# A change to a kernel

A Trainium2 kernel in raw Bass. Each change is traced through the code before it is run; then its result is given, and at the end why.

## The inputs

From the reference program:

~~~python
D_MODEL = 1024
BATCH = 1
SEQ = 128
DEPTH = 1
DEC_BATCH = 1
DEC_SEQ = 512
PAST_LEN = 128
GRID_W = 64
N_FOURIER_GROUPS = 4
FOURIER_GROUP_DIM = 128
D_FOURIER = N_FOURIER_GROUPS * FOURIER_GROUP_DIM
RWKV_HEAD_DIM = 64
D_RWKV = D_MODEL
N_RWKV_HEADS = D_RWKV // RWKV_HEAD_DIM
LORA_W = 64
LORA_A = 64
LORA_G = 128
N_DIR = 2
SHORT_CONV = 3
GN_EPS = 64e-5
N_EXPERTS = 16
CAPACITY_FACTOR = 2
D_EXPERT = 2048
LN_EPS = 1e-5
DEEPNORM_ALPHA = (2.0 * DEPTH) ** 0.25
DEEPNORM_BETA = (8.0 * DEPTH) ** -0.25
IN_WIDTHS = (D_FOURIER, 3 * D_RWKV, N_DIR * LORA_W, N_DIR * LORA_A, LORA_G, D_MODEL, D_MODEL)
D_IN = sum(IN_WIDTHS)
SPLIT_POINTS = tuple(sum(IN_WIDTHS[:i + 1]) for i in range(len(IN_WIDTHS) - 1))
kernel_name = "fnet_rwkv7_ec_moe_diffusion_step"
_drawn_inputs = setup_inputs
def setup_inputs(seed: int = 0) -> dict:
    key = jax.random.key(seed)
    ks = iter(jax.random.split(key, 40))
    nrm = lambda shape, s: jax.random.normal(next(ks), shape, jnp.float32) * s
    D, R, H, N, E, L = D_MODEL, D_RWKV, N_RWKV_HEADS, RWKV_HEAD_DIM, N_EXPERTS, DEPTH
    conv_center = jnp.zeros((SHORT_CONV, 1), jnp.float32).at[SHORT_CONV // 2].set(1.0)
    return {
        "x_prompt": nrm((BATCH, SEQ, D), 1.0),
        "x_sample": nrm((DEC_BATCH, DEC_SEQ, D), 1.0),
        "state_fwd": nrm((DEC_BATCH, L, H, N, N), 0.5),
        "state_bwd": nrm((DEC_BATCH, L, H, N, N), 0.5),
        "c": nrm((DEC_BATCH, D), 1.0),
        "c_ctx": nrm((D,), 1.0),
        "w_ada": nrm((L, D, 6 * D), 0.5 * D ** -0.5),
        "b_ada": nrm((L, 6 * D), 0.02),
        "w_in": nrm((L, D, D_IN), D ** -0.5),
        "conv_w": conv_center + nrm((L, SHORT_CONV, 3 * R), 0.2),
        "w_decay0": jax.random.uniform(next(ks), (L, N_DIR, R), jnp.float32, -6.0, -1.0),
        "w_decay_up": nrm((L, N_DIR, LORA_W, R), 0.1 * LORA_W ** -0.5),
        "a0": nrm((L, N_DIR, R), 0.1),
        "a_up": nrm((L, N_DIR, LORA_A, R), 0.1 * LORA_A ** -0.5),
        "g_up": nrm((L, LORA_G, R), LORA_G ** -0.5),
        "k_k": 0.85 + nrm((L, R), 0.05),
        "k_a": 1.0 + nrm((L, R), 0.05),
        "r_k": nrm((L, H, N), 0.1),
        "gn_g": 1.0 + nrm((L, R), 0.05),
        "gn_b": nrm((L, R), 0.02),
        "w_fo": nrm((L, D_FOURIER, D), D_FOURIER ** -0.5),
        "w_ro": nrm((L, R, D), R ** -0.5),
        "w_out": nrm((L, D, D), DEEPNORM_BETA * D ** -0.5),
        "ln1_g": 1.0 + nrm((L, D), 0.05),
        "ln1_b": nrm((L, D), 0.02),
        "w_router": nrm((L, D, E), D ** -0.5),
        "w_e1": nrm((L, E, D, D_EXPERT), D ** -0.5),
        "w_e3": nrm((L, E, D, D_EXPERT), D ** -0.5),
        "w_e2": nrm((L, E, D_EXPERT, D), DEEPNORM_BETA * D_EXPERT ** -0.5),
        "ln2_g": 1.0 + nrm((L, D), 0.05),
        "ln2_b": nrm((L, D), 0.02),
    }
def setup_inputs(seed=0):
    import zlib
    import numpy as np
    out = dict(_drawn_inputs(seed))
    spreads = {}
    factors = {'state_fwd': 8.0,
     'state_bwd': 8.0,
     'w_decay_up': 7.616,
     'gn_g': 27.6,
     'gn_b': 64.0,
     'ln1_b': 2.833,
     'ln2_b': 2.772}
    for name, (base, spread) in spreads.items():
        noise = np.random.default_rng([zlib.crc32(name.encode()), seed]).standard_normal(out[name].shape)
        drawn = base * np.exp(spread * noise) if base else spread * noise
        out[name] = __import__('jax').numpy.asarray(drawn.astype(out[name].dtype))
    for name, factor in factors.items():
        out[name] = (out[name] * factor).astype(out[name].dtype)
    return out
~~~

## The kernel

This version passes the check below. Parts that the changes do not touch are left out, as marked.

~~~python
from contextlib import ExitStack
import numpy as np
import concourse.bass as bass
from concourse import mybir
F32, F32R, BF16 = mybir.dt.float32, mybir.dt.float32r, mybir.dt.bfloat16
ALU = mybir.AluOpType
ACT = mybir.ActivationFunctionType
P = 128
DM = 1024
KD = DM // P
LAT, CTX = 512, 128
TOK = LAT + CTX
NT = TOK // P
CT = NT - 1
HD = 64
# ... lines 16 to 18 left out
NE = 16
DE = 2048
CAP_L, CAP_C = 2 * LAT // NE, 2 * CTX // NE
CAP = CAP_L + CAP_C
FQ = 4
FW = DE // FQ
LEVELS = 7
DECAY = float(np.exp(-0.5))
ALPHA = float(2.0 ** 0.25)
# ... lines 28 to 57 left out
    c["iota_slot"] = np.tile(np.arange(1, CAP + 1, dtype=np.float32), (P, 1))
# ... lines 59 to 61 left out
def front_phase(nc, d, ident, x, hT, lora):
    CW, CP, NR = 256, 4, 6
    RW = CP * CW
    NL = 3 * P
    with ExitStack() as ctx:
        sb = lambda n, s: ctx.enter_context(nc.sbuf_tensor(n, s, F32))
        sem = lambda n: ctx.enter_context(nc.semaphore(n))
# ... lines 69 to 71 left out
        bias, mod = sb("b_ada_sb", [P, NR, CW]), sb("mod_sb", [P, NR, CW])
# ... lines 73 to 78 left out
        wide = [ctx.enter_context(nc.psum_tensor(f"ps_in{j}", [P, 1024], F32)) for j in range(4)]
# ... lines 80 to 83 left out
        s_mtr, s_mt, s_out = sem("s_modT_tr"), sem("s_modT"), sem("s_mod_out")
        s_w, s_dft = sem("s_w_first"), sem("s_dft")
        s_tr, s_ht = sem("s_x_tr"), [sem("s_hT_dve"), sem("s_hT_act")]
# ... lines 87 to 168 left out
            def turn_x(k):
                if k >= 3:
                    pe.wait_ge(s_ht[(k - 3) % 2], (k - 3) // 2 + 1)
                for t in range(NT):
                    if k == 0:
                        pe.wait_ge(s_x[t], 16)
                    last = pe.transpose(wide[k % 3][:, t * P:(t + 1) * P], x[:, t, k * P:(k + 1) * P], ident[:, :])
                last.then_inc(s_tr, 1)
# ... lines 177 to 257 left out
def scan_phase(nc, d, ident, hT, lora, spare):
    NG, NPROB = NT, 4
    ORDER = [0, 3, 1, 2, 4]
    POS = {g: n for n, g in enumerate(ORDER)}
    GROUPS, CHUNKS, BANKS = ((0, 2), (2, 4), (4, 5)), (slice(0, 4, 3), slice(1, 3, 1), slice(4, 5, 1)), ((0, 1), (2, 3), (4, 5))
# ... lines 263 to 267 left out
    HALVES = (slice(0, HD), slice(HD, P))
# ... lines 269 to 275 left out
    with ExitStack() as ctx:
        sb = lambda n, s, dt=F32: ctx.enter_context(nc.sbuf_tensor(n, s, dt))
        sem = lambda n: ctx.enter_context(nc.semaphore(n))
# ... lines 279 to 287 left out
        sg = [sb(f"sg{n}", [P, TOK]) for n in range(2)]
        rate = [sb(f"rate{n}", [P, TOK]) for n in range(2)]
        G, e1, e2 = sb("G_T", [P, TOK]), sb("e1_T", [P, TOK]), sb("e2_T", [P, TOK])
        AR = [[sb(f"AR{m}{n}", [P, NT, 2, P]) for n in range(2)] for m in range(2)]
        K = [sb(f"K{n}", [P, TOK]) for n in range(2)]
        B = [sb(f"B{n}", [P, TOK]) for n in range(2)]
# ... lines 294 to 298 left out
        TT, M = [spare[:, n * NG * NPROB * P:(n + 1) * NG * NPROB * P].rearrange("p (g q n) -> p g q n", g=NG, q=NPROB)
# ... lines 300 to 320 left out
        s_turn, s_kk, s_pe_turn = sem("s_turn"), sem("s_kk"), sem("s_pe_turn")
# ... lines 322 to 334 left out
        s_mu, s_yc, s_ysq, s_g, s_gs, s_var, s_vare, s_std, s_yg, s_ygo = (
            sem("s_mean_mm"), sem("s_y_centred"), sem("s_y_sq"), sem("s_g_mm"), sem("s_g_sb"), sem("s_var_mm"),
            sem("s_var_eps"), sem("s_std"), sem("s_yg"), sem("s_yg_out"))
        block = ctx.enter_context(nc.Block())
        rows = [("conv_w", 0, 0, 72), ("w_decay0", 1, 0, 16), ("a0", 1, 16, 16), ("k_k", 1, 32, 8), ("k_a", 1, 40, 8),
                ("r_k", 1, 48, 8), ("gn_g", 1, 56, 8), ("gn_b", 1, 64, 8)]
# ... lines 341 to 581 left out
        def _(pe):
# ... lines 583 to 710 left out
            def part(i, m, n, kind):
                at, k = i * 2 * NT + 2 * CHAIN.index(n), CHAIN.index(n) - 1
                for dr in range(2):
# ... lines 714 to 716 left out
                    if kind == "X":
                        if c != CT:
                            pe.wait_ge(s_sp, i * 2 * CT + 2 * n + dr + 1)
                        for h in range(2):
                            cs = slice(h * HD, (h + 1) * HD)
                            last = pe.matmul(X[:, cs], NRR[:, p0 + h, 0, :], Vt[m][:, c, cs], start=(c == CT or h == 0), stop=(c == CT),
                                             skip_group_check=True)
# ... lines 724 to 726 left out
                    if kind == "U":
                        pe.wait_ge(s_xs, at + dr + 1)
                        for h in range(2):
                            cs = slice(h * HD, (h + 1) * HD)
# ... lines 731 to 736 left out
            def output(m, c):
                Y = F[0][:, c * P:(c + 1) * P]
                for dr in range(2):
                    for h in range(2):
                        p, cs = NPROB * POS[c] + 2 * dr + h, slice(h * HD, (h + 1) * HD)
                        pe.matmul(Y[cs, :], U(dr, c)[:, cs], NRR[:, p, 2, :], start=(dr == 0), stop=False, skip_group_check=True)
                        last = pe.matmul(Y[cs, :], Vt[m][:, c, cs], NRR[:, p, 1, :], start=False, stop=(c == CT and dr == 1),
                                         skip_group_check=True)
                if c != CT:
                    for dr in range(2):
                        last = pe.matmul(Y, Sp(dr, c), AR[m][dr][:, c, 1, :], start=False, stop=(dr == 1), skip_group_check=True)
                return last
            def body(i, m, first, last):
# ... lines 750 to 789 left out
                for dr in range(2):
                    last_ = pe.transpose(bank(5)[:, dr * P:(dr + 1) * P], Sctx[dr][:, :], ident[:, :])
# ... lines 792 to 799 left out
        def _(v):
# ... lines 801 to 839 left out
            def operands(i, m, dr, which):
                for n in which:
                    e = (e1, e2)[(3 * dr + n) % 2]
                    v.wait_ge(s_e, 6 * i + 3 * dr + n + 1)
                    if n == 0:
                        ins = v.tensor_tensor(AR[m][dr][:, :, 1, :], chunks(r), chunks(e), ALU.mult)
                    elif n == 1:
                        ins = v.scalar_tensor_tensor(AR[m][dr][:, :, 0, :], chunks(kk), -1.0, chunks(e), ALU.mult, ALU.mult)
                    else:
                        v.tensor_tensor(K[dr][:, :], K[dr][:, :], e[:, :], ALU.mult)
                        ins = v.tensor_tensor(B[dr][:, :], rate[dr][:, :], e[:, :], ALU.mult)
# ... lines 851 to 853 left out
            def front(n, i, m):
                if n in (J_R, J_K, J_V):
# ... lines 856 to 865 left out
                    for c0, c1 in wide:
                        ins = v.scalar_tensor_tensor(dst[:, c0:c1 - 1], ps[:, c0 + 1:c1], cur[m][:, C_CONV2 + n:C_CONV2 + n + 1],
# ... lines 868 to 914 left out
            def masks(i, n):
                g = ORDER[n]
                for dr in range(2):
                    for h in range(2):
                        p = NPROB * n + 2 * dr + h
                        src = b_pair(p)
# ... lines 921 to 926 left out
            def state(i, m, n):
                for dr in range(2):
# ... lines 929 to 931 left out
                    for h in range(2):
                        hs = slice(h * HD, (h + 1) * HD)
                        src, e = b_chain(dr, c)[hs, 2 * P + h * HD:2 * P + (h + 1) * HD], eT[m][hs, dr, 0, c:c + 1]
                        if c == CT:
                            ins = v.tensor_scalar(Sctx[dr][hs, hs], src, e, None, ALU.mult)
# ... lines 937 to 943 left out
            def body(i, m, first, last):
# ... lines 945 to 950 left out
                for rd in range(TOP):
                    for b in range(NGR):
# ... lines 953 to 955 left out
                        if rd < TOP - 1:
                            v.wait_ge(s_dtt, i * NS + n + 1)
                            if rd < TOP - 2:
                                v.tensor_tensor(wide_of(TD, b), wide_of(TD, b), ps_of(b_z(b), b), ALU.add).then_inc(s_tt, 1)
                            else:
                                for hs in HALVES:
                                    ins = v.tensor_tensor(TT[hs, CHUNKS[b], :, hs], wide_of(TD, b)[hs], ps_of(b_z(b), b)[hs], ALU.add)
                                ins.then_inc(s_tt, 1)
                            v.wait_ge(s_dt, i * ND + n + 1)
                            v.tensor_tensor(wide_of(T, b), wide_of(T, b), ps_of(b_dt(b), b), ALU.add).then_inc(s_t, 1)
# ... lines 966 to 972 left out
def merge_phase(nc, d, ident, hT, x1, h2, affT, posT):
    G1, SH2, SC2 = 2 * DM, 3 * DM, 4 * DM
    with ExitStack() as ctx:
        sb = lambda n, s: ctx.enter_context(nc.sbuf_tensor(n, s, F32))
        sem = lambda n: ctx.enter_context(nc.semaphore(n))
# ... lines 978 to 994 left out
        s_w, s_wo, s_vec, s_x = [sem("s_w_merge0"), sem("s_w_merge1")], sem("s_w_out"), sem("s_vec"), sem("s_x_again")
# ... lines 996 to 1006 left out
        def _(sp):
            def load(i, j):
                for n, (src, col) in enumerate(w_src):
                    sp.dma_start(w[j][n][:, :, :], src[:, :, bass.ds(col + (2 * i + j) * P, P)]).then_inc(s_w[j], 16)
# ... lines 1011 to 1016 left out
            for t in range(NT):
                src = d["x_sample"][0, t * P:(t + 1) * P, :] if t < CT else d["x_prompt"][0]
                sp.dma_start(x1[:, t, :], src).then_inc(s_x, 16)
            for j in range(2):
                for dst, col in ((g1b, G1), (sc2, SC2), (sh2, SH2)):
                    sp.dma_start(dst[j][:, :], d["mod"][j:j + 1, col:col + DM].to_broadcast([P, DM])).then_inc(s_vec, 16)
            sp.dma_start(lng[:, :], d["ln1_g"].to_broadcast([P, DM])).then_inc(s_vec, 16)
            sp.dma_start(lnb[:, :], d["ln1_b"].to_broadcast([P, DM])).then_inc(s_vec, 16)
# ... lines 1025 to 1028 left out
            for t in range(NT):
                sp.wait_ge(s_h2, t + 1)
                sp.dma_start(d["x1"][t * P:(t + 1) * P, :], x1[:, t, :]).then_inc(s_x1, 16)
                sp.dma_start(d["h2"][t * P:(t + 1) * P, :], h2[:, t, :]).then_inc(s_x1, 16)
            sp.wait_ge(s_x1, 2 * 16 * NT)
        @block.scalar
        def _(act):
            with act.Fori(0, KD // 2) as i:
                for j in range(2):
                    act.wait_ge(s_mt, 2 * i + j + 1)
                    for n in range(2):
                        act.wait_ge(s_mm, 8 * i + 4 * j + n + 1)
                        act.activation(gate[n][:, :], F[n][:, 0:TOK], ACT.Sigmoid).then_inc(s_gate, 1)
# ... lines 1042 to 1044 left out
            for t in range(NT):
# ... lines 1046 to 1048 left out
                act.activation(h2T[t % 2][:, :, :], F[t % 2][:, :].rearrange("p (k n) -> p k n", k=KD), ACT.Copy).then_inc(s_h2s, 1)
# ... lines 1050 to 1054 left out
        def _(pe):
            with pe.Fori(0, KD // 2) as i:
                for j in range(2):
                    pe.wait_ge(s_w[j], 64 * i + 64)
# ... lines 1059 to 1097 left out
        def _(v):
            v.sem_inc(s_mt, 1)
            with v.Fori(0, KD // 2) as i:
                for j in range(2):
# ... lines 1102 to 1106 left out
                    v.tensor_tensor(mT[:, bass.ds(2 * i + j, 1), :].rearrange("p a n -> p (a n)"), gate[0][:, :], gate[1][:, :],
                                    ALU.add).then_inc(s_mt, 1)
            v.wait_ge(s_vec, 16 * 8)
            v.wait_ge(s_x, 16 * NT)
            for j in range(2):
                v.tensor_scalar(sc2[j][:, :], sc2[j][:, :], 1.0, None, ALU.add)
            for t in range(NT):
                j = t // CT
                y = h2[:, t, :]
# ... lines 1116 to 1118 left out
                v.scalar_tensor_tensor(x1[:, t, :], x1[:, t, :], ALPHA, y, ALU.mult, ALU.add)
# ... lines 1120 to 1125 left out
                v.tensor_scalar(mv[:, 2:3], mv[:, 1:2], LN_EPS, None, ALU.add).then_inc(s_st, 1)
# ... lines 1127 to 1129 left out
                v.tensor_scalar(x1[:, t, :], x1[:, t, :], mv[:, 0:1], mv[:, 3:4], ALU.subtract, ALU.mult)
# ... lines 1131 to 1133 left out
                v.tensor_tensor(x1[:, t, :], x1[:, t, :], lnb[:, :], ALU.add)
# ... lines 1135 to 1137 left out
                v.tensor_tensor(y, y, sh2[j][:, :], ALU.add).then_inc(s_h2, 1)
            for t in range(NT):
                if t == 0:
                    v.wait_ge(s_lg, NT)
                v.tensor_reduce(sm[:, 2:3], F[2][:, t * NE:(t + 1) * NE], mybir.AxisListType.X, ALU.max)
                v.drain()
                v.tensor_scalar(sm[:, 0:1], sm[:, 2:3], -1.0, None, ALU.mult).then_inc(s_mx, 1)
                v.wait_ge(s_ex, t + 1)
                v.reciprocal(sm[:, 3:4], sm[:, 1:2])
                v.drain()
                v.tensor_scalar(affT[:, t, 0:NE], affT[:, t, 0:NE], sm[:, 3:4], None, ALU.mult)
            v.drain().then_inc(s_af, 1)
            v.wait_ge(s_at, 1)
            v.memset(ones[:, :], 1.0)
            v.tensor_copy(work[:, :], F[3][0:NE, 0:TOK])
            v.drain()
            for c0, c1, cap in ((0, LAT, CAP_L), (LAT, TOK, CAP_C)):
                for _ in range(cap // 8):
                    v.max(top8[:, :], work[:, c0:c1])
                    v.drain()
                    v.match_replace(work[:, c0:c1], top8[:, :], work[:, c0:c1], -1.0)
                    v.drain()
            v.tensor_scalar(mask[:, :], work[:, :], 0.0, None, ALU.is_lt)
            v.drain()
            for c0, c1 in ((0, LAT), (LAT, TOK)):
                v.tensor_tensor_scan(pos[:, c0:c1], ones[:, c0:c1], mask[:, c0:c1], float(CAP_L if c0 else 0), ALU.mult, ALU.add)
            v.drain()
            v.tensor_tensor(pos[:, :], pos[:, :], mask[:, :], ALU.mult).then_inc(s_pos, 1)
            v.wait_ge(s_pt, 1)
# ... lines 1167 to 1245 stand in the diff
            sp.wait_ge(s_ln2, 32)
            for j in range(2):
# ... lines 1248 to 1304 stand in the diff
                if not last:
# ... lines 1306 to 1314 stand in the diff
        def _(pe):
            def slots(n):
                pe.wait_ge(s_sel, n + 1)
# ... lines 1318 to 1325 stand in the diff
                if h == 0:
                    pe.wait_ge(s_xg[j], 16 * n + 16)
                if m == 0:
                    pe.wait_ge(s_ids, n + 1)
                else:
                    pe.wait_ge(s_xt, 4 * n + m)
# ... lines 1332 to 1460 stand in the diff
    with ExitStack() as ctx:
        sb = lambda n, s, dt=F32: ctx.enter_context(nc.sbuf_tensor(n, s, dt))
        sem = lambda n: ctx.enter_context(nc.semaphore(n))
        x = sb("x_summed", [P, NT, DM])
        stats, mv = sb("ln2_stats", [P, NT, 2, 6]), sb("ln2_mv", [P, NT, 4])
        s_x = [sem(f"s_x_summed{t}") for t in range(NT)]
        s_st, s_sd, s_rs, s_sc = sem("s_ln2_var"), sem("s_ln2_std"), sem("s_ln2_root"), sem("s_ln2_scaled")
        s_fin, s_out = [sem(f"s_final{t}") for t in range(NT)], sem("s_final_out")
        block = ctx.enter_context(nc.Block())
        @block.sync
        def _(sp):
            for t in range(NT):
                sp.dma_start(x[:, t, :], d["x1"][t * P:(t + 1) * P, :]).then_inc(s_x[t], 16)
            for t in (0, 2, 1, 4, 3):
                sp.wait_ge(s_fin[t], 1)
                dst = d["y_sample"][0, t * P:(t + 1) * P, :] if t < CT else d["y_prompt"][0]
                sp.dma_start(dst, x[:, t, :]).then_inc(s_out, 16)
            sp.wait_ge(s_out, 16 * NT)
        @block.scalar
        def _(act):
            for t in range(NT):
                act.wait_ge(s_st, t + 1)
                act.activation(mv[:, t, 2:3], mv[:, t, 2:3], ACT.Sqrt).then_inc(s_sd, 1)
                if t in ASIDE:
                    act.wait_ge(s_rs, t + 1)
                    act.activation(x[:, t, :], x[:, t, :], ACT.Copy, scale=mv[:, t, 3:4]).then_inc(s_sc, 1)
        @block.gpsimd
        def _(g_):
            for n, t in enumerate(ASIDE):
                g_.wait_ge(s_sc, n + 1)
                g_.tensor_tensor(x[:, t, :], x[:, t, :], lnb[:, :], ALU.add).then_inc(s_fin[t], 1)
        @block.vector
        def _(v):
            for t in range(NT):
# ... lines 1495 to 1500 left out
                v.tensor_scalar(mv[:, t, 2:3], mv[:, t, 1:2], EPS, None, ALU.add).then_inc(s_st, 1)
                v.scalar_tensor_tensor(x[:, t, :], x[:, t, :], mv[:, t, 0:1], lng[:, :], ALU.subtract, ALU.mult)
# ... lines 1503 to 1505 left out
                if t not in ASIDE:
                    v.scalar_tensor_tensor(x[:, t, :], x[:, t, :], mv[:, t, 3:4], lnb[:, :], ALU.mult, ALU.add).then_inc(s_fin[t], 1)
def layer(nc, d):
    sb = lambda ctx, n, s: ctx.enter_context(nc.sbuf_tensor(n, s, F32))
    with ExitStack() as whole:
        ident = sb(whole, "ident_sb", [P, P])
        h_both = sb(whole, "h_both", [P, KD * TOK])
        hT = h_both[:, :].rearrange("p (k t) -> p k t", k=KD)
        h2 = h_both[:, :].rearrange("p (t n) -> p t n", t=NT)
        affT, posT = sb(whole, "affT", [P, NT, NE]), sb(whole, "posT", [P, NT, NE])
        with ExitStack() as mixer:
            x1 = sb(mixer, "x1", [P, NT, DM])
            with ExitStack() as lo:
                lora = [sb(lo, f"lora{n}", [P, TOK]) for n in range(3)]
                first = nc.free_semaphores[0]
                front_phase(nc, d, ident, x1, hT, lora)
                nc.sync.sem_clear(range(first, nc.free_semaphores[0]))
                scan_phase(nc, d, ident, hT, lora, x1[:, :, :].rearrange("p t n -> p (t n)"))
            merge_phase(nc, d, ident, hT, x1, h2, affT, posT)
        with ExitStack() as late:
            ln2 = [sb(late, f"x_gathered{j}", [P, DM]) for j in range(2)]
# ... lines 1527 to 1533 left out
def kernel(**inputs):
# ... lines 1535 to 1542 left out
    for name, shape in OUTPUTS:
        d[name] = nc.dram_tensor(f"out_{name}", shape, F32, kind="ExternalOutput").ap()
    d["mod"] = nc.dram_tensor("mod_scratch", (2, 6 * DM), F32).ap()
# ... lines 1546 to 1548 left out
    d["h2"] = nc.dram_tensor("h2_scratch", (TOK, DM), F32).ap()
# ... lines 1550 to 1552 left out
~~~

## The check

Each version is built for the chip and then run in the instruction-level simulator with its race detector on. The run must end, and the outputs must be finite and agree with the reference within bounds. A version can fail by a data race, a semaphore race, a deadlock, NaN or inf, wrong values, a read of memory that it has not written, or a refusal by the build. The simulator fills memory that was never written with NaN and refuses most reads of bytes that still belong to an earlier tile.

## Change 1, to the kernel above

~~~diff
--- before.py
+++ after.py
@@ -1167,79 +1167,90 @@
             v.tensor_copy(posT[:, :, 0:NE], F[2][:, 512:512 + NT * NE].rearrange("p (t e) -> p t e", t=NT))
 def expert_phase(nc, d, ident, affT, posT, spare):
     G2 = 5 * DM
-    NST, FK, NR = 2 * FQ, FW // P, NE // 2
+    NR, HF, KQ = NE // 2, 2, 4
+    FH, FK = DE // HF, DE // HF // P
+    NBUF, STEP, ROUND = 8, 6, 24
     W1, W3, W2 = range(3)
+    A, B = slice(0, CAP_L), slice(CAP_L, CAP)
+    GRP = [slice(32 * g, 32 * g + CAP_C) for g in range(4)]
+    UP, DOWN = slice(HD, P), slice(0, HD)
     with ExitStack() as ctx:
         sb = lambda n, s, dt=F32: ctx.enter_context(nc.sbuf_tensor(n, s, dt))
         sem = lambda n: ctx.enter_context(nc.semaphore(n))
-        pair = lambda n, s: [sb(f"{n}_{x}", s, F32R) for x in ("hi", "lo")]
-        shape = [[P, KD, FW], [P, KD, FW], [P, FK, DM]]
-        with ExitStack() as landing:
-            raw = [[landing.enter_context(nc.sbuf_tensor(f"w{n}_raw{j}", sh, F32)) for j in range(2)] for n, sh in zip((1, 3, 2), shape)]
-        low_of = [[sb(f"w{n}_lo{j}", sh, F32R) for j in range(2)] for n, sh in zip((1, 3, 2), shape)]
-        high_of = [sb(f"w{n}_hi", sh, F32R) for n, sh in zip((1, 3, 2), shape)]
+        raw = [sb(f"w_piece{b}", [P, KQ, DM]) for b in range(NBUF)]
         iota, tokid = sb("iota_slot_sb", [P, CAP]), sb("tok_id_sb", [P, NT])
         cur, colv = sb("slot_cur", [P, NT, 2]), sb("gate_tok", [P, NT, 2, 2])
         sel_l, sel_c = sb("sel_lat", [P, CT, 2, CAP_L]), sb("sel_ctx", [P, 2, CAP_C])
-        xT = [pair(f"xT{j}", [P, KD, CAP]) for j in range(2)]
+        xT = [sb(f"xT{j}", [P, KD, CAP]) for j in range(2)]
         slot_tok = [sb(f"slot_tok{j}", [CAP, 1], mybir.dt.uint32) for j in range(2)]
+        row = [sb(f"row_out{j}", [CAP, 1], mybir.dt.uint32) for j in range(2)]
         xg = [t[0:CAP, :] for t in spare]
-        gt = [sb(f"gate_slot{j}", [CAP, 2]) for j in range(2)]
-        gN = sb("gate_slot_next", [CAP, 2])
-        hs = [sb(f"hidden{j}", [CAP, FW]) for j in range(2)]
-        hT = pair("hiddenT", [P, FK, CAP])
-        ye = [sb(f"ye{j}", [CAP, DM + 2]) for j in range(2)]
+        gt, gN = [[sb(f"{n}{j}", [CAP, 2]) for j in range(2)] for n in ("gate_slot", "gate_slot_next")]
         g2row = sb("gate2_slot", [CAP, DM])
-        row = [sb(f"row_out{j}", [CAP, 1], mybir.dt.uint32) for j in range(2)]
-        psH = [ctx.enter_context(nc.psum_tensor(f"ps_h{j}", [P, 1024], F32)) for j in range(2)]
-        psY = ctx.enter_context(nc.psum_tensor("ps_y", [P, 1024], F32))
-        psT = ctx.enter_context(nc.psum_tensor("ps_t", [P, 512], F32))
+        sg, sgB = sb("sigmoid_lat", [P, FH]), sb("sigmoid_ctx", [P, 512])
+        hid, hidB = sb("hidden_lat", [CAP_L, FH]), sb("hidden_ctx", [HD, 512])
+        hT = sb("hiddenT", [P, FK, CAP])
+        ye = [sb(f"ye{j}", [CAP, DM]) for j in range(2)]
+        psA = ctx.enter_context(nc.psum_tensor("ps_h_lat", [P, FH], F32))
+        psB = ctx.enter_context(nc.psum_tensor("ps_h_ctx", [P, 512], F32))
+        psT = ctx.enter_context(nc.psum_tensor("ps_t", [P, 1024], F32))
+        psY = ctx.enter_context(nc.psum_tensor("ps_y_lat", [P, 512], F32))
+        psYB = ctx.enter_context(nc.psum_tensor("ps_y_ctx", [P, 512], F32))
         psG = ctx.enter_context(nc.psum_tensor("ps_gather", [P, 512], F32))
-        s_raw = [[sem(f"s_w{n}_landed{j}") for j in range(2)] for n in (1, 3, 2)]
-        s_hi, s_lo = [[sem(f"s_w{n}_{x}") for n in (1, 3, 2)] for x in ("hi", "split")]
-        s_used = [sem("s_w1_used"), sem("s_w3_used"), sem("s_w2_used")]
+        s_raw, s_used = [sem(f"s_piece{b}") for b in range(NBUF)], sem("s_pieces_used")
         s_cst, s_turn, s_fetch, s_g2 = sem("s_moe_const"), sem("s_load_turn"), sem("s_fetch_turn"), sem("s_gate2")
         s_sel, s_id, s_ids, s_xtr, s_xt = sem("s_sel"), sem("s_slot_mm"), sem("s_slot_tok"), sem("s_x_turned"), sem("s_xT")
         s_xg = [sem("s_x_gathered0"), sem("s_x_gathered1")]
-        s_sg, s_hh, s_tr, s_hth, s_ht, s_ye = (sem("s_sigmoid"), sem("s_hidden"), sem("s_hidden_tr"),
-                                               sem("s_hiddenT_hi"), sem("s_hiddenT"), sem("s_ye"))
+        s_sg, s_hh, s_tr, s_ht = sem("s_sigmoid"), sem("s_hidden"), sem("s_hidden_tr"), sem("s_hiddenT")
+        s_yc, s_ye, s_pe_turn = sem("s_y_copied"), sem("s_ye"), sem("s_pe_turn2")
         s_out, s_ln2 = [sem("s_ye_out0"), sem("s_ye_out1")], sem("s_ln2_vec")
         block = ctx.enter_context(nc.Block())
         views = [d["w_e1"][0].rearrange("e (k p) f -> p e k f", p=P), d["w_e3"][0].rearrange("e (k p) f -> p e k f", p=P),
                  d["w_e2"][0].rearrange("e (f p) n -> p e f n", p=P)]
         KH = KD // 2
+        at_zero = lambda i: isinstance(i, int) and i == 0
+        tfv = psT[:, :].rearrange("p (b n) -> p b n", b=2)[:, :, 0:FK // 2 * CAP].rearrange("p b (f c) -> p b f c", c=CAP)
         def rounds(eng, body):
             body(0, True, False)
             with eng.Fori(1, NR - 1) as i:
                 body(i, False, False)
             body(NR - 1, False, True)
+        def landed(eng, i, p):
+            b = p % NBUF
+            eng.wait_ge(s_raw[b], 16 * (3 * i + p // NBUF + 1 - (b in (4, 5))))
+        def consumed(eng, i, p):
+            early = isinstance(i, int) and ROUND * i + p < 4
+            eng.wait_ge(s_used, ROUND * i + p + (1 if early else -1))
         @block.sync
         def _(sp):
-            sp.dma_start(iota[:, :], d["iota_slot"]).then_inc(s_cst, 16)
-            sp.dma_start(tokid[:, :], d["tok_id"]).then_inc(s_cst, 16)
-            for j, (r0, r1) in enumerate(((0, CAP_L), (CAP_L, CAP))):
-                sp.dma_start(g2row[r0:r1, :], d["mod"][j:j + 1, G2:G2 + DM].to_broadcast([r1 - r0, DM])).then_inc(s_g2, 16)
-            def load(w, i, s):
-                e = bass.ds(2 * i + s // FQ, 1)
-                q = s % FQ
-                src = views[w][:, e, :, q * FW:(q + 1) * FW] if w != W2 else views[w][:, e, q * FK:(q + 1) * FK, :]
-                sp.dma_start(raw[w][s % 2][:, :, :], src.rearrange("p a k f -> p (a k) f")).then_inc(s_raw[w][s % 2], 16)
+            def load(i, p):
+                s, n = divmod(p, STEP)
+                if n < 4:
+                    e, hf, w = 2 * i + s // 2, s % 2, (W1, W3)[n % 2]
+                    src = views[w][:, bass.ds(e, 1), n // 2 * KQ:(n // 2 + 1) * KQ, hf * FH:(hf + 1) * FH]
+                else:
+                    e, hf = (2 * i - 1, 1) if s == 0 else (2 * i + (s - 1) // 2, (s - 1) % 2)
+                    f0 = hf * FK + (n - 4) * KQ
+                    src = views[W2][:, bass.ds(e, 1), f0:f0 + KQ, :]
+                sp.dma_start(raw[p % NBUF][:, :, :], src.rearrange("p a k f -> p (a k) f")).then_inc(s_raw[p % NBUF], 16)
+            def consts():
+                sp.dma_start(iota[:, :], d["iota_slot"]).then_inc(s_cst, 16)
+                sp.dma_start(tokid[:, :], d["tok_id"]).then_inc(s_cst, 16)
+                for j, rows in enumerate((A, B)):
+                    sp.dma_start(g2row[rows, :], d["mod"][j:j + 1, G2:G2 + DM].to_broadcast([rows.stop - rows.start, DM])).then_inc(s_g2, 16)
             def body(i, first, last):
-                for s in range(NST):
-                    if not (last and s >= NST - 2):
-                        for w in (W1, W3):
-                            sp.wait_ge(s_used[w], NST * i + s + 1)
-                            load(w, i + (s + 2) // NST, (s + 2) % NST)
-                    if not (first and s == 0) and not (last and s == NST - 1):
-                        sp.wait_ge(s_used[W2], NST * i + s)
+                for p in range(ROUND):
+                    if first and p in (4, 5):
+                        continue
+                    if not first or p >= NBUF:
+                        consumed(sp, i, p - NBUF)
                         sp.sem_inc(s_turn, 1)
-                        load(W2, i + (s + 1) // NST, (s + 1) % NST)
-            for s in range(2):
-                load(W1, 0, s)
-                load(W3, 0, s)
-            for s in range(2):
-                load(W2, 0, s)
+                    load(i, p)
+            consts()
             rounds(sp, body)
+            for p in (4, 5):
+                consumed(sp, NR, p - NBUF)
+                load(NR, p)
             sp.wait_ge(s_xt, 4 * NR)
             for t, name in zip(spare, ("ln2_g", "ln2_b")):
                 sp.dma_start(t[:, :], d[name].to_broadcast([P, DM])).then_inc(s_ln2, 16)
@@ -1248,57 +1259,53 @@
                 sp.wait_ge(s_out[j], 16 * NR)
         @block.scalar
         def _(act):
-            def high(w, i, s):
-                act.wait_ge(s_raw[w][s % 2], 16 * (NST // 2 * i + s // 2) + 16)
-                if not (isinstance(i, int) and NST * i + s == 0):
-                    act.wait_ge(s_used[w], NST * i + s)
-                act.activation(high_of[w][:, :, :], raw[w][s % 2][:, :, :], ACT.Copy).then_inc(s_hi[w], 1)
-            def gated(i, j):
-                act.wait_ge(s_used[W2], NST * i + (j + 1) * FQ)
-                if not (isinstance(i, int) and i == 0):
+            def turned_h(i, s):
+                act.wait_ge(s_tr, 4 * i + s + 1)
+                act.activation(hT[:, :, :].rearrange("p (b f) c -> p b f c", b=2), tfv, ACT.Copy).then_inc(s_ht, 1)
+            def sigmoid(i, s):
+                consumed(act, i, STEP * s + 3)
+                act.activation(sg[UP, :], psA[UP, :], ACT.Sigmoid)
+                for g in (2, 3):
+                    ins = act.activation(sgB[GRP[g], :], psB[GRP[g], :], ACT.Sigmoid)
+                ins.then_inc(s_sg, 1)
+            def copied(i, j):
+                consumed(act, i, (2 * j + 3) * STEP - 1)
+                if not at_zero(i):
                     act.wait_ge(s_out[j], 16 * i)
-                act.activation(ye[j][:, DM:DM + 2], gt[j][:, :], ACT.Copy)
-                act.activation(ye[j][:, 0:DM], psY[0:CAP, :], ACT.Copy, scale=gt[j][:, 0:1]).then_inc(s_ye, 1)
+                act.activation(ye[j][A, 0:512], psY[DOWN, :], ACT.Copy)
+                act.activation(ye[j][A, 512:DM], psY[UP, :], ACT.Copy)
+                for g in range(4):
+                    ins = act.activation(ye[j][B, g * 256:(g + 1) * 256], psYB[GRP[g], 0:256], ACT.Copy)
+                ins.then_inc(s_yc, 1)
             def body(i, first, last):
-                for s in range(NST):
-                    more = not (last and s == NST - 1)
-                    if more:
-                        high(W1, i, s + 1)
-                    act.wait_ge(s_used[W3], NST * i + s + 1)
-                    act.wait_ge(s_tr, NST * i + s + 1)
-                    act.activation(hs[s % 2][:, :], psH[s % 2][0:CAP, 0:FW], ACT.Sigmoid).then_inc(s_sg, 1)
-                    if more:
-                        high(W3, i, s + 1)
+                for s in range(4):
+                    if s:
+                        turned_h(i, s - 1)
+                    elif not first:
+                        turned_h(i - 1, 3)
+                    sigmoid(i, s)
                     if s == 0 and not first:
-                        gated(i - 1, 1)
-                    if s == FQ:
-                        gated(i, 0)
-                    high(W2, i, s)
-                    act.wait_ge(s_tr, NST * i + s + 3)
-                    act.activation(hT[0][:, :, :], psT[:, 0:FK * CAP].rearrange("p (f c) -> p f c", c=CAP), ACT.Copy).then_inc(s_hth, 1)
-            high(W1, 0, 0)
-            high(W3, 0, 0)
+                        copied(i - 1, 1)
+                    if s == 2:
+                        copied(i, 0)
             rounds(act, body)
-            gated(NR - 1, 1)
+            turned_h(NR - 1, 3)
+            copied(NR - 1, 1)
         @block.gpsimd
         def _(g_):
             def fetch(n):
                 g_.wait_ge(s_ids, n + 1)
                 g_.sem_inc(s_fetch, 1)
                 for j in range(2):
-                    g_.indirect_dma_start(out=xg[j][:, :], out_offset=None, in_=d["h2"],
+                    g_.indirect_dma_start(out=xg[j], out_offset=None, in_=d["h2"],
                                           in_offset=bass.IndirectOffsetOnAxis(ap=slot_tok[j][:, 0:1], axis=0)).then_inc(s_xg[j], 16)
             def add_rows(i, j):
-                g_.wait_ge(s_ye, 2 * i + j + 2)
-                g_.sem_inc(s_fetch, 1)
-                g_.tensor_copy(row[j][:, :], ye[j][:, DM + 1:DM + 2])
-                g_.tensor_tensor(ye[j][:, 0:DM], ye[j][:, 0:DM], g2row[:, :], ALU.mult)
-                g_.drain()
-                if j == 1 or not (isinstance(i, int) and i == 0):
+                g_.wait_ge(s_ye, 2 * i + j + 1)
+                if j == 1 or not at_zero(i):
                     g_.wait_ge(s_out[1 - j], 16 * i + 16 * j)
                 g_.sem_inc(s_fetch, 1)
                 g_.indirect_dma_start(out=d["x1"], out_offset=bass.IndirectOffsetOnAxis(ap=row[j][:, 0:1], axis=0),
-                                      in_=ye[j][:, 0:DM], in_offset=None, compute_op=ALU.add).then_inc(s_out[j], 16)
+                                      in_=ye[j][:, :], in_offset=None, compute_op=ALU.add).then_inc(s_out[j], 16)
             def body(i, first, last):
                 if not first:
                     add_rows(i - 1, 1)
@@ -1306,9 +1313,6 @@
                     fetch(i + 1)
                 add_rows(i, 0)
             fetch(0)
-            g_.wait_ge(s_g2, 32)
-            g_.tensor_scalar(g2row[:, :], g2row[:, :], 1.0 / ALPHA, None, ALU.mult)
-            g_.drain()
             rounds(g_, body)
             add_rows(NR - 1, 1)
         @block.tensor
@@ -1318,8 +1322,8 @@
                 for j in range(2):
                     o = KH * CAP + 2 * j
                     for t in range(CT):
-                        pe.matmul(psG[0:CAP_L, o:o + 2], sel_l[:, t, j, :], colv[:, t, j, :], start=(t == 0), stop=(t == CT - 1))
-                    last = pe.matmul(psG[CAP_L:CAP, o:o + 2], sel_c[:, j, :], colv[:, CT, j, :], start=True, stop=True)
+                        pe.matmul(psG[A, o:o + 2], sel_l[:, t, j, :], colv[:, t, j, :], start=(t == 0), stop=(t == CT - 1))
+                    last = pe.matmul(psG[B, o:o + 2], sel_c[:, j, :], colv[:, CT, j, :], start=True, stop=True)
                 last.then_inc(s_id, 1)
             def turn_x(n, m):
                 j, h = m // 2, m % 2
@@ -1332,129 +1336,153 @@
                 for k in range(KH):
                     last = pe.transpose(psG[:, k * CAP:(k + 1) * CAP], xg[j][:, (h * KH + k) * P:(h * KH + k + 1) * P], ident[0:CAP, 0:CAP])
                 last.then_inc(s_xtr, 1)
-            def split_product(out, x, w, k, ks, first, last_):
-                pe.matmul(out, x[0][:, k, :], w[0][:, k, ks], start=first, stop=False, skip_group_check=True)
-                pe.matmul(out, x[0][:, k, :], w[1][:, k, ks], start=False, stop=False, skip_group_check=True)
-                return pe.matmul(out, x[1][:, k, :], w[0][:, k, ks], start=False, stop=last_, skip_group_check=True)
-            def hidden(w, i, s):
-                pe.wait_ge(s_lo[w], NST * i + s + 1)
-                if w == W1:
-                    pe.wait_ge(s_hh, NST * i + s + 1)
-                    if s == 0:
-                        pe.wait_ge(s_xt, 4 * i + 2)
-                    if s == FQ:
-                        pe.wait_ge(s_xt, 4 * i + 4)
-                out = psH[s % 2][0:CAP, 0:FW] if w == W1 else psH[s % 2][0:CAP, FW:2 * FW]
-                for k in range(KD):
-                    last = split_product(out, xT[s // FQ], (high_of[w], low_of[w][s % 2][:, :, :]), k, slice(0, FW), k == 0, k == KD - 1)
-                last.then_inc(s_used[w], 1)
+            def hidden(i, s, kh):
+                p, x = STEP * s + 2 * kh, xT[s // 2]
+                if kh == 0:
+                    if s % 2 == 0:
+                        pe.wait_ge(s_xt, 4 * i + s + 2)
+                    if s or not at_zero(i):
+                        pe.wait_ge(s_hh, 4 * i + s)
+                landed(pe, i, p)
+                landed(pe, i, p + 1)
+                pe.sem_inc(s_pe_turn, 1)
+                w1, w3 = raw[p % NBUF], raw[(p + 1) % NBUF]
+                for q in range(KQ):
+                    k = KQ * kh + q
+                    for c in range(2):
+                        cs = slice(c * 512, (c + 1) * 512)
+                        for rows, w in ((DOWN, w3), (UP, w1)):
+                            pe.matmul(psA[rows, cs], x[:, k, A], w[:, q, cs], start=(k == 0), stop=(k == KD - 1))
+                for q in range(KQ):
+                    k = KQ * kh + q
+                    for g in range(4):
+                        w, c = (w3, w1)[g // 2], g % 2
+                        last = pe.matmul(psB[GRP[g], :], x[:, k, B], w[:, q, c * 512:(c + 1) * 512], start=(k == 0), stop=(k == KD - 1))
+                last.then_inc(s_used, 2)
             def turn(i, s):
-                pe.wait_ge(s_hh, NST * i + s + 3)
-                pe.wait_ge(s_ht, NST * i + s + 1)
+                pe.wait_ge(s_hh, 4 * i + s + 1)
+                pe.sem_inc(s_pe_turn, 1)
                 for f in range(FK):
-                    last = pe.transpose(psT[:, f * CAP:(f + 1) * CAP], hs[s % 2][:, f * P:(f + 1) * P], ident[0:CAP, 0:CAP])
+                    pe.transpose(tfv[:, f // 4, f % 4, A], hid[:, f * P:(f + 1) * P], ident[0:CAP_L, 0:CAP_L])
+                for f in range(FK):
+                    rows = GRP[f // 4]
+                    last = pe.transpose(tfv[:, f // 4, f % 4, B], hidB[rows, f % 4 * P:(f % 4 + 1) * P], ident[rows, rows])
                 last.then_inc(s_tr, 1)
             def output(i, s):
-                pe.wait_ge(s_ht, NST * i + s + 2)
-                pe.wait_ge(s_lo[W2], NST * i + s + 1)
-                if s % FQ == 0:
-                    pe.wait_ge(s_ye, 2 * i + s // FQ + 1)
-                for f in range(FK):
-                    for n in range(2):
-                        last = split_product(psY[0:CAP, n * 512:(n + 1) * 512], hT, (high_of[W2], low_of[W2][s % 2][:, :, :]), f, slice(n * 512, (n + 1) * 512),
-                                             s % FQ == 0 and f == 0, s % FQ == FQ - 1 and f == FK - 1)
-                last.then_inc(s_used[W2], 1)
+                p = STEP * (s + 1) + 4
+                hf, n = s % 2, 2 * i + s // 2
+                pe.wait_ge(s_ht, 4 * i + s + 1)
+                if hf == 0 and (s or not at_zero(i)):
+                    pe.wait_ge(s_yc, n)
+                for a in range(2):
+                    if s == 3:
+                        landed(pe, i + 1, p - ROUND + a)
+                    else:
+                        landed(pe, i, p + a)
+                    pe.sem_inc(s_pe_turn, 1)
+                    w = raw[(p + a) % NBUF]
+                    for q in range(KQ):
+                        f = KQ * a + q
+                        first, last_ = hf == 0 and f == 0, hf == 1 and f == FK - 1
+                        for c, rows in enumerate((DOWN, UP)):
+                            pe.matmul(psY[rows, :], hT[:, f, A], w[:, q, c * 512:(c + 1) * 512], start=first, stop=last_)
+                    for q in range(KQ):
+                        f = KQ * a + q
+                        first, last_ = hf == 0 and f == 0, hf == 1 and f == FK - 1
+                        for g in range(4):
+                            last = pe.matmul(psYB[GRP[g], 0:256], hT[:, f, B], w[:, q, g * 256:(g + 1) * 256], start=first, stop=last_)
+                    last.then_inc(s_used, 1)
             def body(i, first, last):
-                for s in range(NST):
-                    before = (i, s - 1) if s else None if first else (i - 1, NST - 1)
-                    hidden(W1, i, s)
-                    if before:
-                        turn(*before)
-                    hidden(W3, i, s)
-                    if s == FQ and not last:
-                        slots(i + 1)
+                for s in range(4):
+                    prev = (i, s - 1) if s else None if first else (i - 1, 3)
+                    hidden(i, s, 0)
+                    if prev:
+                        turn(*prev)
                     if s < 2:
                         turn_x(i, 2 + s)
-                    if s >= NST - 2 and not last:
-                        turn_x(i + 1, s - NST + 2)
-                    if before:
-                        output(*before)
+                    if s == 2 and not last:
+                        slots(i + 1)
+                    if s == 3 and not last:
+                        turn_x(i + 1, 0)
+                    hidden(i, s, 1)
+                    if s == 3 and not last:
+                        turn_x(i + 1, 1)
+                    if prev:
+                        output(*prev)
             slots(0)
             for m in range(2):
                 turn_x(0, m)
             rounds(pe, body)
-            turn(NR - 1, NST - 1)
-            output(NR - 1, NST - 1)
+            turn(NR - 1, 3)
+            output(NR - 1, 3)
         @block.vector
         def _(v):
-            def low(w, i, s):
-                v.wait_ge(s_hi[w], NST * i + s + 1)
-                v.tensor_tensor(low_of[w][s % 2][:, :, :], raw[w][s % 2][:, :, :], high_of[w][:, :, :], ALU.subtract).then_inc(s_lo[w], 1)
             def select(n):
                 v.tensor_copy(cur[:, :, :], posT[:, :, bass.ds(2 * n, 2)])
                 v.tensor_copy(colv[:, :, :, 0], affT[:, :, bass.ds(2 * n, 2)])
                 v.drain()
                 v.tensor_tensor(sel_l[:, :, :, :].rearrange("p t e c -> p (t e) c"),
-                                iota[:, 0:CAP_L].unsqueeze(1).broadcast_to([P, 2 * CT, CAP_L]),
+                                iota[:, A].unsqueeze(1).broadcast_to([P, 2 * CT, CAP_L]),
                                 cur[:, 0:CT, :].rearrange("p t e -> p (t e)").unsqueeze(2).broadcast_to([P, 2 * CT, CAP_L]), ALU.is_equal)
-                v.tensor_tensor(sel_c[:, :, :], iota[:, CAP_L:CAP].unsqueeze(1).broadcast_to([P, 2, CAP_C]),
+                v.tensor_tensor(sel_c[:, :, :], iota[:, B].unsqueeze(1).broadcast_to([P, 2, CAP_C]),
                                 cur[:, CT, :].unsqueeze(2).broadcast_to([P, 2, CAP_C]), ALU.is_equal).then_inc(s_sel, 1)
             def chosen(n):
                 v.wait_ge(s_id, n + 1)
                 ids = [psG[0:CAP, KH * CAP + 2 * j:KH * CAP + 2 * j + 2] for j in range(2)]
-                if not isinstance(n, int) or n > 0:
-                    v.wait_ge(s_ye, 2 * n)
-                v.tensor_copy(slot_tok[0][:, :], ids[0][:, 1:2])
-                v.tensor_copy(slot_tok[1][:, :], ids[1][:, 1:2])
-                v.tensor_copy(gt[0][:, :], ids[0])
-                v.tensor_copy(gN[:, :], ids[1]).then_inc(s_ids, 1)
+                for j in range(2):
+                    v.tensor_copy(slot_tok[j][:, :], ids[j][:, 1:2])
+                    ins = v.tensor_copy(gN[j][:, :], ids[j])
+                ins.then_inc(s_ids, 1)
             def turned(n, m):
                 j, h = m // 2, m % 2
                 v.wait_ge(s_xtr, 4 * n + m + 1)
-                ks, src = slice(h * KH, (h + 1) * KH), psG[:, 0:KH * CAP].rearrange("p (k c) -> p k c", c=CAP)
-                v.tensor_copy(xT[j][0][:, ks, :], src)
-                v.drain()
-                v.tensor_tensor(xT[j][1][:, ks, :], src, xT[j][0][:, ks, :], ALU.subtract).then_inc(s_xt, 1)
+                v.tensor_copy(xT[j][:, h * KH:(h + 1) * KH, :], psG[:, 0:KH * CAP].rearrange("p (k c) -> p k c", c=CAP)).then_inc(s_xt, 1)
+            def gate_up(i, s):
+                v.wait_ge(s_sg, 4 * i + s + 1)
+                v.tensor_tensor(hid[:, :], sg[UP, :], psA[UP, :], ALU.mult)
+                for c in range(2):
+                    v.tensor_tensor(hidB[GRP[c], :], sgB[GRP[2 + c], :], psB[GRP[2 + c], :], ALU.mult)
+                v.drain()
+                v.tensor_tensor(hid[:, :], hid[:, :], psA[DOWN, :], ALU.mult)
+                for c in range(2):
+                    ins = v.tensor_tensor(hidB[GRP[c], :], hidB[GRP[c], :], psB[GRP[c], :], ALU.mult)
+                ins.then_inc(s_hh, 1)
+            def gated(i, j):
+                v.wait_ge(s_yc, 2 * i + j + 1)
+                v.tensor_copy(row[j][:, :], gt[j][:, 1:2])
+                v.scalar_tensor_tensor(ye[j][:, :], ye[j][:, :], gt[j][:, 0:1], g2row[:, :], ALU.mult, ALU.mult).then_inc(s_ye, 1)
             def body(i, first, last):
-                for s in range(NST):
-                    more = not (last and s == NST - 1)
-                    if more:
-                        low(W1, i, s + 1)
-                    if s == 2:
-                        v.wait_ge(s_ye, 2 * i + 1)
-                        v.tensor_copy(gt[1][:, :], gN[:, :])
-                    if s == FQ - 1 and not last:
-                        select(i + 1)
-                    v.wait_ge(s_sg, NST * i + s + 1)
-                    v.tensor_tensor(hs[s % 2][:, :], hs[s % 2][:, :], psH[s % 2][0:CAP, 0:FW], ALU.mult)
-                    v.drain()
-                    v.tensor_tensor(hs[s % 2][:, :], hs[s % 2][:, :], psH[s % 2][0:CAP, FW:2 * FW], ALU.mult).then_inc(s_hh, 1)
-                    if more:
-                        low(W3, i, s + 1)
-                    if s == FQ and not last:
-                        chosen(i + 1)
+                for s in range(4):
                     if s < 2:
                         turned(i, 2 + s)
-                    if s >= NST - 2 and not last:
-                        turned(i + 1, s - NST + 2)
-                    low(W2, i, s)
-                    v.wait_ge(s_hth, NST * i + s + 1)
-                    v.tensor_tensor(hT[1][:, :, :], psT[:, 0:FK * CAP].rearrange("p (f c) -> p f c", c=CAP), hT[0][:, :, :],
-                                    ALU.subtract).then_inc(s_ht, 1)
+                    if s == 1:
+                        v.drain()
+                        for j in range(2):
+                            v.tensor_copy(gt[j][:, :], gN[j][:, :])
+                        if not last:
+                            select(i + 1)
+                    if s == 2 and not last:
+                        chosen(i + 1)
+                    if s == 3 and not last:
+                        turned(i + 1, 0)
+                    gate_up(i, s)
+                    if s == 3 and not last:
+                        turned(i + 1, 1)
+                    if s == 0 and not first:
+                        gated(i - 1, 1)
+                    if s == 2:
+                        gated(i, 0)
             v.wait_ge(s_cst, 32)
             for j in range(2):
                 v.tensor_copy(colv[:, :, j, 1], tokid[:, :])
-            v.sem_inc(s_hh, 2)
-            v.sem_inc(s_tr, 2)
-            v.sem_inc(s_ht, 1)
-            v.sem_inc(s_ye, 1)
             select(0)
             chosen(0)
+            v.wait_ge(s_g2, 32)
+            v.tensor_scalar(g2row[:, :], g2row[:, :], 1.0 / ALPHA, None, ALU.mult)
             for m in range(2):
                 turned(0, m)
-            low(W1, 0, 0)
-            low(W3, 0, 0)
             rounds(v, body)
+            gated(NR - 1, 1)
 def combine_phase(nc, d, lng, lnb):
     EPS = LN_EPS / (ALPHA * ALPHA)
     ASIDE = (1, 3)
~~~

### Trace

1. Hunks in order.
- Constants: HF=2, FH=1024, FK=8, NBUF=8, STEP=6, ROUND=24; row slices A=0:64, B=64:80, GRP[g]=32g:32g+16.
- Buffers: eight `raw` pieces [128,4,1024] replace the hi/lo splits. New are plain F32 `xT`, `sg`, `sgB`, `hid`, `hidB`, one `hT`, and a `gN` pair.
- PSUM: psA, psB, psT, psY, psYB, psG.
- Semaphores: `s_raw[8]`, one `s_used`, `s_yc`, `s_pe_turn`; the hi/lo semaphores and the preset increments go.
- Queues: sync gets one piece stream; scalar gets `turned_h`, `sigmoid`, `copied`; gpsimd loses the g2row and row work; tensor gets `hidden`, `turn`, `output` over column tiles; vector gets `gate_up`, `gated`.

2. Space. The pieces take 8×16384=131072 bytes per partition. The other expert tensors sum to 34940 (ye 8192, xT 5120, g2row, sg and hid 4096 each, hT 2560, sgB, hidB and sel_l 2048 each, small ones 636). The printed outer tensors add 512+20480+640+8192=29824. The total is 195836, well under about 208 KiB. PSUM banks: 2+1+2+1+1+1=8, exactly full.

3. Piece order. `hidden(i,s,kh)` uses p=6s+2kh and p+1; `output(i,s-1)` uses 6s+4 and 6s+5; for the previous round's s=3 these are pieces 4 and 5 of the next round. PE program order is therefore 0,1,2,3,(4,5),6,..., the load order. On the load side, n=0..3 gives W1,W3,W1,W3 with k halves 0,0,1,1, as `hidden` reads them. n=4,5 gives W2 with e=2i−1, hf=1 at s=0 and e=2i+(s−1)//2 otherwise, which matches `output(i,s')` for s'=s−1. At the end `load(NR,4)` has e=15, in range.

4. Could the landing count be off by the skipped pieces? Buffer 4 receives pieces 12 and 20 in round 0, then 4, 12, 20 in round 1. Piece 4 of round 1 is its third load, so 48; `landed(1,4)` gives 16*(3+0+1−1)=48. Piece 10 (buffer 2) in round 0 waits 32, its second load. One buffer never has two loads in flight, since a reload waits for consumption.

5. Could the consumed count be off? Pieces 0..3 bring `s_used` to 4; piece g≥6 ends at g−1. `consumed(0,6)` waits 5, met at 6 after `hidden(0,1,0)`. Round 0's loads of p=12,13 wait 3 and 4 for pieces that do not exist, into virgin buffers; harmless. Round 1, p=0 waits 24−8−1=15, the count at piece 16. The last loads wait 187 and 188. The increment of 2 sits on the last matmul reading both buffers, and MATMULs complete in program order, so a partial count frees nothing early. The Trainium skill describes compute increments as 1; whether `then_inc(s_used, 2)` is refused is not shown.

6. PSUM groups. psA holds w3 in partitions 0:64 and w1 in 64:128; the column halves are two banks. psB holds four groups, one per quadrant. `start` at k==0 clears only the bank × the quadrants written, so interleaved groups do not clear one another. psY and psYB follow the same pattern with `hf == 0 and f == 0`. All these matmuls have K=128, so they differ only in column tile, which the Trainium skill's PSUM page allows in one bank. `skip_group_check` is absent now; the groups are disjoint by quadrant. Output start 96 is a legal tile position by the TensorE page.

7. Do transposes of different row tiles meet in one bank? `hid` f0..3 go to bank 0 and f4..7 to bank 1, from rows 0:64. `hidB` f0..3 use rows 0:16 into bank 0; f4..7 use rows 32:48 into bank 1. The rows-0 and rows-32 tiles thus land in separate banks, and each overlaps the earlier 64-row tile. `ident[rows, rows]` shares the partitions. Each tfv half has 4×80=320 columns, fully written before `turned_h` reads it.

8. psT and hT reuse: `turn(i,s)` waits only `s_hh`. Yet PE first issued `output(i,s-1)`, which waited `s_ht >= 4i+s`, so the earlier scalar read is finished. Conversely hT is rewritten after `s_tr`, raised by a transpose issued behind that output. Both directions are ordered.

9. psA, psB, sg, hid. `hidden` at kh=0 waits `s_hh >= 4i+s`, after the vector's reads. `sigmoid(0,0)` waits 4 and `sigmoid(0,1)` waits 8, the ends of their hidden halves. `turn(i,s-1)` sits before `hidden(i,s,1)`, so hid has been read before the next `gate_up`. Scalar and vector do not share these banks in time, because `s_sg` follows the last sigmoid. Every vector multiply there takes one SBUF and one PSUM tensor, so neither the dual-PSUM rule nor the two-quadrant SBUF rule bites. Sigmoid writes only the regions that are read, so no unwritten sg rows enter.

10. Output path. `copied(i,0)` waits through piece 17 and `copied(i,1)` through piece 29, i.e. pieces 16,17 and the next round's 4,5. It covers all 80 rows of ye, 1024 columns. PE restarts psY after `s_yc >= 2i+s//2`. `gated` multiplies by gt and g2row and writes row; the row of the next use is protected because `copied` waits `s_out[j] >= 16 * i` first. gt is loaded at s=1, with drains in `gate_up` before `gated(i,0)` at s=2; `gated(i,1)` runs at the next round's s=0, before gt changes. `add_rows` waits 2i+j+1, the exact count now that the preset is gone, and still serialises the accumulating DMAs by `s_out[1 - j]`.

11. Does dropping the `s_ye` wait in `chosen` expose slot_tok? `chosen(i+1)` follows `turned(i,3)`, whose PE transposes waited for both gathers. The same chain protects xg from `fetch(i+1)`. slots(i+1) waits `s_sel`, raised after `turned(i,3)`, so psG has no reader then; `turn_x` waits `s_ids` or `s_xt`. xT[0] is rewritten at s=3, after hidden(i,1,1); xT[1] after hidden(i,3,1).

12. Deadlock walk. Round 0: loads 0..3, 6, 7 issue freely; hidden(0,0,0) needs `s_xt` 2, supplied before the rounds. turn_x(0,2) precedes hidden(0,0,1), and vector's turned(0,2) precedes gate_up(0,0). Middle round, s=2: turn(i,1), slots(i+1), hidden(i,2,1); vector's chosen(i+1) precedes gate_up(i,2), in agreement. At s=3, turn_x(i+1,0) needs fetch(i+1), which needs chosen and gated(i−1,1) from s=0. The tail runs turn, `turned_h`, output, `copied`, `gated`, `add_rows`, with pieces 4,5 loaded.

13. Weighing: no ordering, coverage or value fault follows from the printed lines. The riskiest new access is `turn` rewriting psT without its own wait, closed by `pe.wait_ge(s_ht, 4 * i + s + 1)` in the preceding output. What remains is possible objection to the ungated interleaved groups, base 96 or the increment of 2. The forecast is a pass.

Verdict before the run: it passes the check (chance of passing: 77 in 100).

### Result

The version deadlocked.

~~~text
DeadlockException: Deadlock detected!
simulate(): machine quiescent with 7 timeline(s) still parked — deadlock:
  The program has branches, so an instruction said to be still to come may never run.
  Core 0: ACT is stuck at I-10131 (EventSemaphore, just before kernel.py:1275): s_pieces_used (Sem226) is 192 and must be >= 196. Everything found on this core that adds to it has run; PE I-12097 (Matmult, kernel.py:1393) is the last in program order.
  Core 0: SP is stuck at I-12327 (UnconditionalBranch, just after kernel.py:1256): s_ye_out1 (Sem246) is 112 and must be >= 128. PL I-10223 (DMACopy, kernel.py:1307) would add 16, but comes 2 instructions after I-10220, where PL is stuck.
  Core 0: PE is stuck at I-12335 (EventSemaphore, just after kernel.py:1393): barrier_Pool_Activation_PE_DVE_SP_release (Sem97) is 0 and must be >= 1. PL I-12342 (EventSemaphore, just before kernel.py:1519) would add 4, but comes 6 instructions after I-10220, where PL is stuck; 1 more instruction would add to it.
  Core 0: PL is stuck at I-10220 (EventSemaphore, just before kernel.py:1307): s_ye (Sem243) is 15 and must be >= 16. DVE I-12326 (TensorScalarPtr, kernel.py:1453) would add 1, but comes 1 instruction after I-12325, where DVE is stuck.
  Core 0: DVE is stuck at I-12325 (TensorCopy, kernel.py:1452): s_y_copied (Sem242) is 15 and must be >= 16. ACT I-10137 (Activation, kernel.py:1278) would add 1, but comes 6 instructions after I-10131, where ACT is stuck.
~~~

## Trying a fix

ACT waits in the last `copied(NR - 1, 1)` for 196 on `s_pieces_used`, which stands at 192 with every increment run. DVE, PL and SP wait in turn on `s_y_copied`, `s_ye` and `s_ye_out1`. PE adds 24 per round, 192 in eight. `consumed` with i = 7 and p = 29 asks 168 + 29 - 1 = 196. That offset leaves out only pieces 4 and 5 of round 0; the tail goes from piece 191 to 196 and 197, since pieces 192 to 195 belong to no round. Step 5's rule, piece g ends at g - 1, fails there. A repair must subtract four more past the last round, best in `consumed` beside its `early` case. SP's tail waits, 187 and 188, name real pieces and stay.

~~~diff
--- before.py
+++ after.py
@@ -1221,5 +1221,6 @@
         def consumed(eng, i, p):
             early = isinstance(i, int) and ROUND * i + p < 4
-            eng.wait_ge(s_used, ROUND * i + p + (1 if early else -1))
+            late = isinstance(i, int) and ROUND * i + p >= ROUND * NR
+            eng.wait_ge(s_used, ROUND * i + p + (1 if early else -5 if late else -1))
         @block.sync
         def _(sp):
~~~

The last copy now waits for 197 - 5 = 192, the increment on PE's final output matmul, so psY and psYB are complete when read. Only that call reaches g >= 192; loop calls carry a register and keep -1. The freed chain then gives `s_ye` 16 and `s_ye_out1` 128. No space or new increment is added. The remaining risk is a value or race fault that the stop hid in the last rows or in the final comparison. Chance of passing: 86 in 100.

The patched version passed the check.

The run confirms that the wait for 192 is met, and the check found no later fault behind it; the patched version was not run on a chip. The patch cures the fault and gives up no overlap: 192 is the count at the last output matmul, and earlier calls keep their thresholds. Another place to mend is `copied`, which for the last expert could wait on `s_used` for `ROUND * NR` directly; the unpatched `consumed` would take one from that number and leave the last increment uncounted.

## Why change 1 failed

A wait for at least a count is met only if the program's increments add up to that count without first having to pass the wait. For i up to 6, `copied(i, 1)` rightly counts the next round's `hidden` halves, which PE runs before `output(i, 3)`; after the last round PE runs no `hidden`.

Before the change each weight had its own counter: `gated` waited on `s_used[W2]`, which only `output` raised, so its last wait, 8·7+8=64, was the total. A chip would hang too, since no further increment exists.

The trace in hindsight. Step 5 stated "piece g≥6 ends at g−1" for every piece, resting on step 3's consumption order, which the tail does not follow. Step 10 carried the rule on with "`copied(i,1)` through piece 29, i.e. pieces 16,17 and the next round's 4,5", without substituting i=7. Step 12 closed the tail with "The tail runs turn, `turned_h`, output, `copied`, `gated`, `add_rows`" and put no semaphore value on it; the tail stops at `copied`.

The total could be had from the diff: `hidden` adds 2 twice and `output` adds 1 twice in each of 32 stages.

Step 5 did check the last loads' waits, 187 and 188, which are right, but not the scalar wait that uses the same helper. Step 13's "no ordering, coverage or value fault follows from the printed lines" overlooks this wait, so its forecast of a pass is false; its possible objections did not occur in the patched version.

To carry over. When a helper turns a position in a software-pipelined stream into a semaphore threshold, evaluate every caller in the peeled last round and compare it with the total that the increments add. Pieces that the pipeline skips at its end shift the count just as those skipped at its start do.
